# A change to a kernel

A Trainium2 kernel in raw Bass. Each change is traced through the code before it is run; then its result is given, and at the end why.

## The inputs

From the reference program:

~~~python
D_MODEL = 1024
BATCH = 1
SEQ = 512
DEPTH = 1
HEAD_DIM = 64
N_MIX_HEADS = D_MODEL // HEAD_DIM
HEADS_PER_MIXER = N_MIX_HEADS // 4
GROUP_WIDTH = HEADS_PER_MIXER * HEAD_DIM
Q_BLOCK = 128
MOBA_BLOCK = 256
MOBA_TOPK = 3
MLA_Q_RANK = D_MODEL // 4
MLA_KV_RANK = D_MODEL // 8
MLA_NOPE = HEAD_DIM
MLA_ROPE = HEAD_DIM // 2
MLA_V = HEAD_DIM
ROPE_THETA = 10000.0
DILATED_BRANCHES = ((128, 1), (512, 4), (2048, 16))
SWA_WINDOW = 128
SWA_KV_HEADS = 2
SWA_KV_WIDTH = SWA_KV_HEADS * HEAD_DIM
D_FF = 4 * D_MODEL
EPS = 1e-6
NEG = -1e30
COL_WIDTHS = (GROUP_WIDTH, GROUP_WIDTH, GROUP_WIDTH,
              MLA_Q_RANK, MLA_KV_RANK, MLA_ROPE,
              GROUP_WIDTH, GROUP_WIDTH, GROUP_WIDTH,
              GROUP_WIDTH, SWA_KV_WIDTH, SWA_KV_WIDTH)
IN_COLS = sum(COL_WIDTHS)
DEPTH_2 = 2
GRID_W = 64
CTX_LEN = 256
N_MIXERS = 4
NEG_INF = -1e30
F32 = jnp.float32
HY_ORDER = 2
HY_SHORT = 3
HY_EMB = 33
HY_FFN = 64
HY_FAST_DECAY = 0.3
HY_SLOW_DECAY = 1.5
SW_HQ = 16
def setup_inputs(seed=0):
    out = dict(first_inputs(seed))
    for name, value in second_inputs(seed + 1).items():
        if name != "x":
            out[name + "_2"] = value
    return out
def setup_inputs(seed=0):
    import zlib
    import numpy as np
    out = dict(_drawn_inputs(seed))
    spreads = {}
    factors = {'moba_q_g': 8.0,
     'moba_k_g': 8.0,
     'mla_qlat_g': 6.769,
     'mla_kvlat_g': 4.285,
     'mla_q_g': 6.448,
     'mla_k_g': 6.579,
     'dil_q_g': 8.0,
     'dil_k_g': 8.0,
     'swa_q_g': 8.0,
     'swa_k_g': 8.0,
     'swa_sinks': 200.0,
     'group_out_g': 3.55,
     'mlp_norm_g': 3.678,
     'ctx_2': 4.925,
     'ada_b_2': 3.053,
     'norm1_w_2': 8.0,
     'norm2_w_2': 40.684,
     'final_norm_w_2': 24.833,
     'hy_b_in_2': 7.391,
     'hy_short_b_2': 6.934,
     'hy_ffn_b1_2': 3.607,
     'hy_sin_freq_2': 8.0,
     'hy_b_out_2': 64.0,
     'sw_sink_2': 8.0,
     'c_ctx_2': 2.953}
    for name, (base, spread) in spreads.items():
        noise = np.random.default_rng([zlib.crc32(name.encode()), seed]).standard_normal(out[name].shape)
        drawn = base * np.exp(spread * noise) if base else spread * noise
        out[name] = jnp.asarray(drawn.astype(out[name].dtype))
    for name, factor in factors.items():
        out[name] = (out[name] * factor).astype(out[name].dtype)
    return out
~~~

## The kernel

This version passes the check below. Parts that the changes do not touch are left out, as marked.

~~~python
from contextlib import ExitStack
import numpy as np
import concourse.bass as bass
from concourse import mybir
ALU = mybir.AluOpType
ACT = mybir.ActivationFunctionType
F32 = mybir.dt.float32
F32R = mybir.dt.float32r
AX_X = mybir.AxisListType.X
P = 128
D = 1024
KD = D // P
SEQ = 512
CTX = 256
TOK = SEQ + CTX
LT, CT = SEQ // P, CTX // P
# ... lines 17 to 19 left out
HD = 64
IN_COLS = 2464
HEADS = 4
MLA_DIM = 96
N_EXP = 16
CAP_L, CAP_C = 2 * SEQ // N_EXP, 2 * CTX // N_EXP
NS = 3
# ... lines 27 to 34 left out
VEC_ROWS = [
# ... lines 36 to 48 left out
        self.handle = handle
        self.base = 0
    def at(self, n):
        return n + self.base
class Link:
    def __init__(self, eng, signal, start=0):
        self.eng, self.counter, self.start, self.n = eng, signal, start, 0
# ... lines 56 to 62 left out
        self.core, self.name = core, f"{name}{core.stages}"
        self.mem = ExitStack()
        self.used = []
    def sb(self, name, shape, dt=F32):
        return self.mem.enter_context(self.core.nc.sbuf_tensor(f"{self.name}_{name}", shape, dt))
    def ps(self, name, banks=1):
        return self.mem.enter_context(self.core.nc.psum_tensor(f"{self.name}_{name}", [P, banks * 512], F32))
    def counter(self, name, total):
        s = self.core.counter(name)
        self.used.append((s, total))
        return s
# ... lines 74 to 81 left out
class Core:
    def __init__(self, nc, ins, consts, ctx):
        self.nc, self.ins, self.consts, self.ctx = nc, ins, consts, ctx
        self.counters = {}
        self.stages = 0
        sb = lambda n, s: ctx.enter_context(nc.sbuf_tensor(n, s, F32))
# ... lines 88 to 95 left out
        self.freed = self.counter("ring_freed")
        self.chunks = []
        self.issued = 0
        self.reserved = 0
        self.used = 0
    def counter(self, name):
        if name not in self.counters:
            self.counters[name] = Counter(self.ctx.enter_context(self.nc.semaphore(name)))
        return self.counters[name]
    def col(self, name, i=0, n=None):
        at, size = VEC_AT[name]
        return self.vec[:, at + i:at + i + (size - i if n is None else n)]
    def slot(self, n):
        return self.ring[n % NS]
# ... lines 110 to 116 left out
        for dst, src in place(self.slot(n)):
# ... lines 118 to 137 left out
def by_k(slot, width=CW, k=KD):
    return slot[:, 0:k * width].rearrange("p (k n) -> p k n", k=k)
MOD_CHUNKS = 24
def modulation_stage(core):
    nc = core.nc
    n0 = core.used
    Q = 4
    with Stage(core, "mod") as st:
# ... lines 146 to 160 left out
        with st.run() as block:
# ... lines 162 to 187 left out
            def _(pe):
# ... lines 189 to 197 left out
                for r in range(MOD_CHUNKS):
# ... lines 199 to 201 left out
                    for k in range(KD):
                        q = slice(32 * (k % Q), 32 * (k % Q + 1))
                        last = nc.tensor.matmul(pr[r % 2][q, :], c_cols[:, k, :], by_k(core.slot(n0 + r))[:, k, :], start=(k < Q), stop=(k >= KD - Q),
                                                tile_position=(0, 32 * (k % Q)))
# ... lines 206 to 220 left out
def norm_stage(core, name, streams, dst=None):
    nc = core.nc
    x, h = core.x, core.h
    with Stage(core, name) as st:
# ... lines 225 to 230 left out
        odd = st.sb("odd", [P, 2, width])
# ... lines 232 to 287 left out
def product_stage(core, name, widths, tokens, tiles, move, by, take, then=None):
# ... lines 289 to 396 left out
def residual_stage(core, name, gate=None):
# ... lines 398 to 417 left out
def down_stage(core, u):
# ... lines 419 to 424 left out
    with Stage(core, "down") as st:
# ... lines 426 to 435 left out
        def raw(n):
            f, half = n // 2, n % 2
            return by_k(core.slot(n0 + f // 4), D, 4)[:, f % 4, half * CW:(half + 1) * CW]
        with st.run() as block:
# ... lines 440 to 449 left out
            def _(pe):
                for n in range(pieces):
                    f, half = n // 2, n % 2
# ... lines 453 to 462 left out
            def _(act):
                for n in range(pieces):
                    f, half = n // 2, n % 2
# ... lines 466 to 475 left out
            def _(dve):
                for n in range(pieces):
                    f, half = n // 2, n % 2
# ... lines 479 to 482 left out
                    nc.vector.tensor_tensor(w_lo[:, n % B, :], raw(n), w_hi[:, n % B, :], ALU.subtract).then_inc(w_low.handle, 1)
# ... lines 484 to 486 left out
def rms_rows(nc, act, squares, x, scratch, signal):
    nc.scalar.activation(scratch, x, ACT.Square).then_inc(signal.handle, 1)
# ... lines 489 to 501 left out
        at, offs = 0, []
        for _, heads, _ in spans:
# ... lines 504 to 535 left out
def mla_stage(core, cols, q, kf, ukv):
    nc, ins = core.nc, core.ins
    with Stage(core, "mla") as st:
# ... lines 539 to 542 left out
        lat = st.sb("lat", [P, 3, SEQ])
# ... lines 544 to 547 left out
        pl = [st.ps(f"pl{i}") for i in range(3)]
# ... lines 549 to 563 left out
        with st.run() as block:
# ... lines 565 to 573 left out
            def _(pe):
# ... lines 575 to 580 left out
                for t in range(LT):
# ... lines 582 to 587 left out
                    nc.tensor.matmul(pk[t % 2][:], lat[:, 2, t * P:(t + 1) * P], uk[:], start=True, stop=True).then_inc(up_k.handle, 1)
            @block.scalar
            def _(act):
                for t in range(LT):
                    act.wait_ge(up_k.handle, up_k.at(t + 1))
                    nc.scalar.copy(ukv[:, t, :], pk[t % 2][:]).then_inc(k_kept.handle, 1)
# ... lines 594 to 601 left out
            def _(pool):
                for t in range(LT):
                    pool.wait_ge(k_kept.handle, k_kept.at(t + 1))
                    nc.gpsimd.tensor_copy(kf[:, t, :, 0:HD], ukv[:, t, :].rearrange("p (h w) -> p h w", h=HEADS)[:, :, 0:HD]).then_inc(k_built.handle, 1)
                    nc.gpsimd.tensor_copy(kf[:, t, :, HD:MLA_DIM], cols[:, t, B_KR:B_KR + 32].unsqueeze(1).to_broadcast([P, HEADS, 32])).then_inc(k_built.handle, 1)
            @block.vector
            def _(dve):
                link = Link(dve, chain)
                for j, g in enumerate((core.col("mla_qlat_g", 0, 1), core.col("mla_qlat_g", 1, 1), core.col("mla_kvlat_g"))):
                    dve.wait_ge(turned.handle, turned.at(j + 1))
                    nc.vector.tensor_scalar(lat[:, j, :], pl[j][:], g, None, ALU.mult).then_inc(lat_kept.handle, 1)
# ... lines 613 to 622 left out
                for i, v in enumerate((q, kf)):
                    flat = v[:].rearrange("p t h w -> p (t h) w")
# ... lines 625 to 635 left out
def turn_heads_stage(core, name, jobs, zero=(), extra=None):
    nc = core.nc
    with Stage(core, name) as st:
        bank = [st.ps(f"bank{i}", 2) for i in range(4)]
# ... lines 640 to 643 left out
        with st.run() as block:
# ... lines 645 to 662 left out
            def _(act):
                if extra is not None:
                    act.wait_ge(loaded.handle, loaded.at(16 * extra(None, None)))
                for i, (src, tiles, w, dst, gain, scale) in enumerate(jobs):
                    if by[i] == "act":
                        act.wait_ge(turned.handle, turned.at(i + 1))
                        nc.scalar.activation(dst, bank[i % 4][0:w, 0:tiles * P], ACT.Copy, scale=scale if gain is None else gain).then_inc(kept["act"].handle, 1)
# ... lines 670 to 682 left out
def attention_stage(core, name, turns, per, dim, q_tiles, keys, q, k_of, v_of, bias_of, out_of, sink_of=None):
# ... lines 684 to 688 left out
    with Stage(core, name) as st:
# ... lines 690 to 720 left out
        with st.run() as block:
# ... lines 722 to 770 left out
            def _(dve):
                def bias(it, g):
# ... lines 773 to 778 left out
                    for b, (k0, n, bs) in enumerate(pieces[i]):
                        src = ps_s[g % 2][:, b * 512:b * 512 + n]
# ... lines 781 to 808 left out
            def _(act):
# ... lines 810 to 817 left out
                def turn_of_heads(it):
                    exp(it, 0)
                    for g in range(steps):
# ... lines 821 to 825 left out
                        nc.scalar.copy(pt[:, g % 2, 0:n], ps_t[g % nt][:, 0:n]).then_inc(copied.handle, 1)
                run(act, turn_of_heads)
def group_norm_stage(core, o):
    nc = core.nc
    G, W = 4, 256
# ... lines 831 to 834 left out
        bank = [st.ps(f"bank{i}") for i in range(2)]
# ... lines 836 to 875 left out
def turn_tokens_stage(core, name, src, dst, tiles):
    nc = core.nc
    with Stage(core, name) as st:
        bank = [st.ps(f"bank{i}") for i in range(4)]
# ... lines 880 to 882 left out
        with st.run() as block:
# ... lines 884 to 892 left out
            def _(act):
                for i, (t, j) in enumerate(todo):
                    if i % 2 == 0:
                        act.wait_ge(turned.handle, turned.at(i + 1))
                        nc.scalar.copy(dst[:, t, j * 512:(j + 1) * 512], bank[i % 4][:]).then_inc(kept[0].handle, 1)
# ... lines 898 to 903 left out
def first_block(core):
    nc, ins = core.nc, core.ins
    norm_stage(core, "norm_a", [(0, SEQ, core.col("attn_norm_g"), None, None)])
    with Stage(core, "mixers") as mx:
        cols = mx.sb("cols", [P, LT, IN_COLS])
# ... lines 909 to 918 left out
        for g, (name, dim) in enumerate((("moba", HD), ("mla", MLA_DIM), ("dil", HD), ("swa", HD))):
            with Stage(core, f"g_{name}") as gs:
# ... lines 921 to 938 left out
                for hd in range(HEADS):
                    for dst, at, heads, j in ((qT, (A_Q, 0, C_Q, D_Q)[g], HEADS, 0), (kT, (A_K, 0, C_K, D_K)[g], kv, 1)):
                        if hd >= heads:
                            continue
                        if name == "mla":
                            src = lambda t, v=(q96, k96)[j], hd=hd: v[:, t, hd, :]
                            jobs.append((src, LT, dim, dst[0:dim, hd, :], None, float(dim) ** -0.5 if j == 0 else 1.0))
                        else:
                            src = lambda t, c=at + hd * HD: cols[:, t, c:c + HD]
# ... lines 948 to 971 left out
QC = 256
TURNS = D // QC
# ... lines 974 to 982 left out
def hyena_stage(core, gate):
# ... lines 984 to 986 left out
    with Stage(core, "hyena") as st:
# ... lines 988 to 1007 left out
        lat = [st.ps(f"lat{i}") for i in range(2)]
        ctx = [st.ps(f"ctx{i}") for i in range(2)]
# ... lines 1010 to 1032 left out
        gated = st.counter("hy_gated", 2 * TURNS)
# ... lines 1034 to 1040 left out
        def flat(v):
            return v.rearrange("p f n -> p (f n)")
        with st.run() as block:
# ... lines 1044 to 1046 left out
            def _(sp):
                core.used = n0 + 3 * TURNS
                for dst, src in ((net_z, core.consts["filter_z"]), (net_w1[:], ins["hy_ffn_w1_2"]), (net_w2[:], ins["hy_ffn_w2_2"]),
                                 (net_col[:, 0:1], ins["hy_ffn_b1_2"].unsqueeze(1)), (net_col[:, 1:2], ins["hy_ffn_b2_2"].unsqueeze(1)),
                                 (net_col[:, 2:3], ins["hy_sin_freq_2"][0].unsqueeze(1)), (net_col[:, 3:4], ins["hy_sin_freq_2"][1].unsqueeze(1))):
                    sp.dma_start(dst, src).then_inc(net_loaded.handle, 16)
# ... lines 1053 to 1064 left out
            def _(pe):
# ... lines 1066 to 1149 left out
                def turn(it):
# ... lines 1151 to 1154 left out
                    for o in range(2):
                        if o == 0:
                            pe.wait_ge(convolved.handle, it * NP + convolved.at(2))
                        else:
                            pe.wait_ge(gated.handle, it * 2 + gated.at(1))
# ... lines 1160 to 1178 left out
                    pe.wait_ge(gated.handle, it * 2 + gated.at(2))
# ... lines 1180 to 1190 left out
            def await_item(eng, it, what, n):
# ... lines 1192 to 1195 left out
            def _(pool):
# ... lines 1197 to 1200 left out
                pool.sem_inc(core.freed.handle, 1)
                pool.wait_ge(ip_done.handle, ip_done.at(6))
                pool.sem_inc(core.freed.handle, 1)
# ... lines 1204 to 1210 left out
                with pool.Fori(0, TURNS - 1) as it:
                    multiply(it, 0)
                    await_item(pool, it, "proj", 3)
                    pool.sem_inc(core.freed.handle, 1)
                    multiply(it, 1)
                    pool.wait_ge(convolved.handle, it * NP + convolved.at(2 * NP))
                    pool.sem_inc(core.freed.handle, 1)
                    await_item(pool, it, "out", KD - 1)
                    pool.sem_inc(core.freed.handle, 1)
# ... lines 1220 to 1222 left out
                pool.sem_inc(core.freed.handle, 1)
            @block.scalar
            def _(act):
                def keep_even(it, m0, e0):
                    for s in range(6):
                        act.wait_ge(sp_done.handle, it * SP + sp_done.at(m0 + s + 1))
                        act.wait_ge(sp_free.handle, it * SP + sp_free.at(m0 + s - 2 + 1 + 4))
                        nc.scalar.copy(even[:, s % 2, :], spec[(m0 + s) % 4][:, 0:QC]).then_inc(even_kept.handle, 1)
# ... lines 1231 to 1254 left out
                for i in range(NP):
# ... lines 1256 to 1259 left out
                    if i in (1, 3):
                        layer = i // 2
                        act.wait_ge(net_reduced.handle, net_reduced.at(layer + 1))
                        nc.scalar.activation((net_h1, h2[:])[layer], net_arg, ACT.Sin).then_inc(net_bent.handle, 1)
# ... lines 1264 to 1267 left out
            def _(dve):
                def combine(it, link, m0, e0, dst):
                    for a in range(2):
                        for f in range(3):
# ... lines 1272 to 1275 left out
                            odd = spec[m % 4][:, QC:2 * QC]
# ... lines 1277 to 1282 left out
                def make_taps(it, link, o):
                    for t in range(6):
# ... lines 1285 to 1288 left out
                        nc.vector.tensor_tensor(taps[:, 1, t, :], t1[:, 0:QC], t1[:, QC:2 * QC], ALU.subtract).then_inc(taps_made.handle, 1)
                        dve.wait_ge(taps_made.handle, it * 12 + taps_made.at(6 * o + t + 1))
                def products(it, link, o):
# ... lines 1292 to 1308 left out
                    nc.vector.tensor_tensor(flat(pq[:, 1, 1]), lo[1], hi[1], ALU.add).then_inc(combined.handle, 1)
                def gates(it, link, o):
                    for j in range(2):
                        i = await_item(dve, it, "back", 2 * o + j)
                        b = core.vec[:, bass.ds(it * 2 + (VEC_AT["hy_filter_bias_2"][0] + o * KD + j), 1)]
                        y = lambda tile, n: tile[:, 0:n].rearrange("p (a i) -> p a i", a=2)
                        nc.vector.scalar_tensor_tensor(out=y(t1[:], SEQ), in0=parity(u[:, j], 0, SEQ), scalar=b, in1=y(lat[i % 2][:], SEQ), op0=ALU.mult, op1=ALU.add)
                        ins_ = nc.vector.scalar_tensor_tensor(out=y(t2[:], CTX), in0=parity(u[:, j], CTX_AT, CTX), scalar=b, in1=y(ctx[i % 2][:], CTX), op0=ALU.mult, op1=ALU.add)
                        ins_.then_inc(ip_dve.handle, 1)
                        dve.wait_ge(ip_dve.handle, it * ND + ip_dve.at(2 * o + j + 1 + 2))
                        xo = u[:, 2 + 2 * o + j]
                        nc.vector.tensor_tensor(parity(u[:, j], 0, SEQ), y(t1[:], SEQ), parity(xo, 0, SEQ), ALU.mult)
                        last = nc.vector.tensor_tensor(parity(u[:, j], CTX_AT, CTX), y(t2[:], CTX), parity(xo, CTX_AT, CTX), ALU.mult)
                        if j == 0:
                            link(last)
                        else:
                            last.then_inc(gated.handle, 1)
                            dve.wait_ge(gated.handle, it * 2 + gated.at(o + 1))
# ... lines 1327 to 1335 left out
                for layer in range(2):
                    dve.wait_ge(net_done.handle, net_done.at(layer + 1))
# ... lines 1338 to 1346 left out
                    dve.wait_ge(net_bent.handle, net_bent.at(layer + 1))
# ... lines 1348 to 1359 left out
                def turn(it):
# ... lines 1361 to 1368 left out
                    for o in range(2):
# ... lines 1370 to 1375 left out
                        gates(it, link, o)
                    for j in range(KD):
                        i = await_item(dve, it, "out", j)
                        dve.wait_ge(ip_dve.handle, it * ND + ip_dve.at(4 + j + 2))
                        nc.vector.scalar_tensor_tensor(out=x[:, j, 0:SEQ], in0=lat[i % 2][:], scalar=gate[0][:, j:j + 1], in1=x[:, j, 0:SEQ], op0=ALU.mult, op1=ALU.add)
                        nc.vector.scalar_tensor_tensor(out=x[:, j, SEQ:TOK], in0=ctx[i % 2][:, 0:CTX], scalar=gate[1][:, j:j + 1], in1=x[:, j, SEQ:TOK], op0=ALU.mult, op1=ALU.add).then_inc(ip_dve.handle, 1)
# ... lines 1382 to 1384 left out
                turn(TURNS - 1)
                assert links == [LINKS_PER_TURN] * 2, links
# ... lines 1387 to 1393 stand in the diff
    E = N_EXP
# ... lines 1395 to 1408 stand in the diff
        top = st.sb("top", [P, tiles])
        total = st.sb("total", [P, tiles])
# ... lines 1411 to 1421 stand in the diff
        bank = [st.ps(f"bank{i}") for i in range(4)]
        halves = [(t, j) for t in range(tiles) for j in range(2)]
# ... lines 1424 to 1436 left out
        picked = st.counter("route_picked", 1)
        gathers = [(d, c, "l") for d in range(KD) for c in range(2)] + ([(d, 0, "c") for d in range(KD)] if ctx else [])
# ... lines 1439 to 1445 stand in the diff
        chain = st.counter("route_chain", 0)
        spans = [(0, SEQ, CAP_L)] + ([(SEQ, CTX, CAP_C)] if ctx else [])
        n_links = []
        with st.run() as block:
            @block.sync
            def _(sp):
                sp.dma_start(router[:], ins["moe_router_2"][layer].rearrange("(k p) e -> p k e", p=P)).then_inc(loaded.handle, 16)
                sp.dma_start(number[:], core.consts["slot_number"]).then_inc(loaded.handle, 16)
            @block.tensor
            def _(pe):
# ... lines 1456 to 1477 left out
                for t in range(tiles):
                    last = nc.tensor.transpose(pa[:, t * E:(t + 1) * E], pos[:, t * P:(t + 1) * P], core.ident[0:E, 0:E])
                last.then_inc(turned.handle, 1)
                pe.wait_ge(picked.handle, picked.at(1))
                pe.wait_ge(tok_split.handle, tok_split.at(2 * LT))
                pe.wait_ge(tok_kept.handle, tok_kept.at(len(halves)))
                for i, (d, c, s) in enumerate(gathers):
                    if i >= 4:
                        pe.wait_ge(kept[i % 2].handle, kept[i % 2].at((i - 4) // 2 + 1))
                    tt = range(LT) if s == "l" else range(CT)
                    for t in tt:
                        rhs = pick_l[:, t, 8 * c:8 * c + 8, :] if s == "l" else pick_c[:, t]
                        parts = (tok_hi[:, t], tok_lo[:, t]) if s == "l" else (tok_ctx[t],)
                        for n, part in enumerate(parts):
# ... lines 1492 to 1505 stand in the diff
                d, c, s = gathers[i]
                if s == "l":
                    return xe_l[:, 8 * c:8 * c + 8, d, :], bank[i % 4][:].rearrange("p (e s) -> p e s", s=CAP_L)
                return xe_c[:, :, d, :], bank[i % 4][:].rearrange("p (e s) -> p e s", s=CAP_C)
            @block.scalar
            def _(act):
                for i, (t, j) in enumerate(halves):
                    if i == 3:
                        act.wait_ge(shifted.handle, shifted.at(1))
                        nc.scalar.activation(aff[:], aff[:], ACT.Exp).then_inc(raised.handle, 1)
                    act.wait_ge(tok_turned.handle, tok_turned.at(i + 1))
                    dst = tok_hi[:, t] if t < LT else tok_ctx[t - LT]
                    nc.scalar.copy(dst[:, j * 512:(j + 1) * 512], bank[i % 4][:]).then_inc(tok_kept.handle, 1)
                for i in range(0, ng, 2):
# ... lines 1520 to 1525 stand in the diff
                    for i, (t, j) in list(enumerate(halves))[first:last]:
                        dve.wait_ge(tok_kept.handle, tok_kept.at(i + 1))
                        o = slice(j * 512, (j + 1) * 512)
                        nc.vector.tensor_tensor(tok_lo[:, t, o], bank[i % 4][:], tok_hi[:, t, o], ALU.subtract).then_inc(tok_split.handle, 1)
                link = Link(dve, chain)
                dve.wait_ge(scored.handle, scored.at(1))
                nc.vector.tensor_copy(rows, pr[0:E, 0:cols]).then_inc(scores_kept.handle, 1)
                dve.wait_ge(scores_turned.handle, scores_turned.at(1))
                logits = pl[:, 0:tiles * E].rearrange("p (t e) -> p t e", e=E)
                link(nc.vector.tensor_reduce(top[:], logits, AX_X, ALU.max))
                nc.vector.tensor_tensor(aff[:], logits, top[:].unsqueeze(2).to_broadcast([P, tiles, E]), ALU.subtract).then_inc(shifted.handle, 1)
# ... lines 1537 to 1539 left out
                nc.vector.tensor_tensor(aff[:], aff[:], total[:].unsqueeze(2).to_broadcast([P, tiles, E]), ALU.mult).then_inc(softmaxed.handle, 1)
# ... lines 1541 to 1544 left out
                for c0, n, cap in spans:
                    src = rows
                    for _r in range(cap // 8):
                        link(nc.vector.max(best[:], src[:, c0:c0 + n]))
                        link(nc.vector.match_replace(work[:, c0:c0 + n], best[:], src[:, c0:c0 + n], -1.0))
                        src = work
                link(nc.vector.tensor_scalar(sel, work, 0.0, None, ALU.is_lt))
                for c0, n, cap in spans:
                    last = nc.vector.tensor_tensor_scan(pos[:, c0:c0 + n], one[:, 0:n], sel[:, c0:c0 + n], 0.0, ALU.mult, ALU.add)
                link(last)
                nc.vector.tensor_tensor(pos, pos, sel, ALU.mult).then_inc(placed.handle, 1)
                low(3, 2 * LT)
# ... lines 1557 to 1580 stand in the diff
                    nc.vector.tensor_copy(dst, bank[i % 4][:, 0:SEQ if s == "l" else CTX]).then_inc(spread_kept.handle, 1)
                n_links.append(link.n)
        st.used = [(s, n) if s is not chain else (chain, n_links[0]) for s, n in st.used]
GU_CHUNKS, DOWN_CHUNKS = 4, 2
FF_E = 1024
FH, FQ = 512, 256
EXPERT_ORDER = []
for _e in range(N_EXP):
    EXPERT_ORDER += [("gu", _e, _i) for _i in range(GU_CHUNKS)]
    if _e:
        EXPERT_ORDER += [("down", _e - 1, _i) for _i in range(DOWN_CHUNKS)]
EXPERT_ORDER += [("down", N_EXP - 1, _i) for _i in range(DOWN_CHUNKS)]
# ... lines 1593 to 1597 left out
def scatter_plan(ctx, spare, more):
    plan, ready = [], []
    last = len(EXPERT_ORDER) - 1
    owner = {}
    def bank(banks):
        b = min(banks, key=lambda b: owner.get(b, -1))
        owner[b] = len(plan)
        return b
    for n, (what, e, i) in enumerate(EXPERT_ORDER):
# ... lines 1607 to 1609 left out
        if what == "down" and i == DOWN_CHUNKS - 1:
            if e % 2 == 1:
                ready += [(2, ("l", e // 2, d)) for d in range(KD)]
            if ctx and e % 4 == 3:
                ready += [(2, ("c", e // 4, d)) for d in range(KD)]
# ... lines 1615 to 1621 stand in the diff
    E = N_EXP
    at = {item: n for n, item in enumerate(EXPERT_ORDER)}
    streams = ("l", "c") if ctx else ("l",)
    with Stage(core, "experts") as st:
        act_l = st.sb("act_l", [P, FH])
        hid_l = st.sb("hid_l", [P, FH])
        turn_l = st.sb("turn_l", [P, 4, 2, CAP_L])
        if ctx:
            act_c = st.sb("act_c", [P, FQ])
# ... lines 1631 to 1637 stand in the diff
            banks, spare, more = [st.ps("psc"), pg_l, pu_l, pg_c, pu_c], [0], [1, 2, 3, 4]
        else:
            banks, spare, more = [st.ps(f"psc{i}") for i in range(3)] + [pg_l, pu_l], [0, 1, 2], [3, 4]
        plan = scatter_plan(ctx, spare, more)
        place = {item[1:4]: m for m, item in enumerate(plan)}
        silu_done = {s: st.counter(f"ex_silu_done_{s}", E) for s in streams}
        hid_made = {s: st.counter(f"ex_hid_made_{s}", E) for s in streams}
# ... lines 1645 to 1650 stand in the diff
            eng.wait_ge(core.freed.handle, n0 + at[item] + 1)
        def scattered_of(s, group):
            return scattered.at(place[s, group, KD - 1] + 1)
        with st.run() as block:
            @block.sync
            def _(sp):
                core.reserved = 0
                core.used = n0 + len(EXPERT_ORDER)
                core.stream(sp, core.used)
            @block.tensor
# ... lines 1661 to 1689 stand in the diff
                        pe.wait_ge(turn_kept[streams[-1]].handle, turn_kept[streams[-1]].at(e))
                    for c in range(4):
                        last = nc.tensor.transpose(pt[:, c * P:(c + 1) * P], hid_l[:, c * P:(c + 1) * P], core.ident[:])
                    last.then_inc(turned["l"].handle, 1)
                def turn_ctx(e):
                    pe.wait_ge(hid_made["c"].handle, hid_made["c"].at(e + 1))
                    pe.wait_ge(turn_kept["l"].handle, turn_kept["l"].at(e + 1))
                    for c in range(2):
                        last = nc.tensor.transpose(pt[:, c * P:(c + 1) * P], hid_c[:, c * P:(c + 1) * P], core.ident[:])
                    last.then_inc(turned["c"].handle, 1)
# ... lines 1700 to 1710 stand in the diff
                m = 0
                for n, (what, e, i) in enumerate(EXPERT_ORDER):
                    core.await_chunk(pe, n0 + n)
                    if what == "gu":
                        if i == 0 and e:
                            for s in streams:
                                pe.wait_ge(hid_made[s].handle, hid_made[s].at(e))
# ... lines 1718 to 1722 left out
                    else:
                        if i == 0:
                            if e == E - 1:
                                turn_lat(e)
                                if ctx:
                                    turn_ctx(e)
                            for s in streams:
# ... lines 1730 to 1735 stand in the diff
                        m += 1
            @block.scalar
            def _(act):
                def silu(e):
                    await_used(act, ("gu", e, GU_CHUNKS - 1))
                    if e:
                        act.wait_ge(hid_made["l"].handle, hid_made["l"].at(e))
                    nc.scalar.activation(act_l[:], pg_l[:], ACT.Silu).then_inc(silu_done["l"].handle, 1)
                    if ctx:
                        if e:
                            act.wait_ge(hid_made["c"].handle, hid_made["c"].at(e))
                        nc.scalar.activation(act_c[:], pg_c[:, 0:FQ], ACT.Silu).then_inc(silu_done["c"].handle, 1)
                def keep_turned(e):
                    act.wait_ge(turned["l"].handle, turned["l"].at(e + 1))
                    nc.scalar.copy(turn_l[:].rearrange("p c h s -> p (c h s)"), pt[:]).then_inc(turn_kept["l"].handle, 1)
                    if ctx:
                        act.wait_ge(turned["c"].handle, turned["c"].at(e + 1))
# ... lines 1753 to 1763 stand in the diff
                        rows = slice((e % 4) * CAP_C, (e % 4 + 1) * CAP_C)
                        for q in range(4):
                            last = nc.scalar.copy(y_c[rows, e // 4 % 2, FQ * q:FQ * (q + 1)], py_c[CAP_C * q:CAP_C * (q + 1), 0:FQ])
                        last.then_inc(y_kept["c"].handle, 1)
                for e in range(E):
# ... lines 1769 to 1772 left out
                keep_y(E - 1)
            @block.vector
            def _(dve):
                def product(e):
                    for s in streams:
                        a, u, v = (act_l[:], pu_l[:], hid_l[:]) if s == "l" else (act_c[:], pu_c[:, 0:FQ], hid_c[:])
# ... lines 1779 to 1785 stand in the diff
                        dve.wait_ge(added.handle, added.at(m - KD + 1))
                    c0, n, j = (0, SEQ, 0) if s == "l" else (SEQ, CTX, 1)
                    nc.vector.scalar_tensor_tensor(out=x[:, d, c0:c0 + n], in0=banks[bank][:, 0:n], scalar=gate[j][:, d:d + 1], in1=x[:, d, c0:c0 + n],
                                                   op0=ALU.mult, op1=ALU.add).then_inc(added.handle, 1)
                m = 0
# ... lines 1791 to 1808 stand in the diff
    with Stage(core, "axial") as st:
        rope = st.sb("rope", [P, 2, LT, 32])
# ... lines 1811 to 1841 left out
def attention_layer(core, gate):
    nc, ins = core.nc, core.ins
    KV, REP, W = 4, 4, 1536
    with Stage(core, "swa2") as st:
        cols = st.sb("cols", [P, LT + CT, W])
        lat, both = list(range(LT)), list(range(LT + CT))
# ... lines 1848 to 1885 left out
def second_block(core, out, debug):
    def mod(layer, i, s):
        at = layer * 48 + i * KD
        return core.mod[:, at:at + KD, s]
    def streams(layer, gain, i, both):
        g = lambda: core.col(gain, layer * KD, KD)
        lat = [(0, SEQ, g(), mod(layer, i + 1, 0), mod(layer, i, 0))]
# ... lines 1893 to 1909 left out
        core = Core(nc, ins, consts, ctx)
# ... lines 1911 to 1924 left out
def constants():
# ... lines 1926 to 1946 left out
    for name, L in (("l", SEQ), ("c", CTX)):
# ... lines 1948 to 1954 left out
        both = np.stack([window, window], axis=1)
        both[0, 1, :] = 0.0
        win_all.append(both[order].reshape(-1, P, 2, D).transpose(1, 0, 2, 3))
        half = L // 2
        freq = np.arange(half) + 0.5
        pos = [np.arange(0, L, 2), np.arange(1, L, 2)]
# ... lines 1961 to 1998 left out
def pack_vectors(inputs):
    cols = [np.asarray(inputs[name], np.float32).reshape(-1, P) for rows in VEC_ROWS for name, _ in rows]
    packed = np.zeros((P, 3 * P), np.float32)
    for (name, _), part in zip((row for rows in VEC_ROWS for row in rows), cols):
        at, n = VEC_AT[name]
        packed[:, at:at + n] = part.T
    return packed
def pack(inputs):
    flat = lambda parts: np.concatenate([np.ascontiguousarray(p).reshape(-1) for p in parts])
# ... lines 2008 to 2045 left out
~~~

## The check

Each version is built for the chip and then run in the instruction-level simulator with its race detector on. The run must end, and the outputs must be finite and agree with the reference within bounds. A version can fail by a data race, a semaphore race, a deadlock, NaN or inf, wrong values, a read of memory that it has not written, or a refusal by the build. The simulator fills memory that was never written with NaN and refuses most reads of bytes that still belong to an earlier tile. The race detector takes semaphore waits and drains, with what follows from them, as order. Queue order serves between TensorE's matmuls and transposes, except in the row-tile case below; on another engine it does not order a compute instruction's write after an earlier compute instruction's read, whatever the distance. It also counts as data races, when nothing orders them, two engines on one PSUM bank and 32-partition quadrant, reads included; two matmuls from different row tiles of one tiling mode into one bank and quadrant; and two Pool instructions in which different Q7 cores both read or both write the same 16 partitions, the cores being counted from each operand's start partition. A wait on an engine's compute instruction covers its earlier compute instructions. Most reads of SBUF or PSUM bytes last written under another tensor's name are refused, padding included.

## Change 1, to the kernel above

~~~diff
--- before.py
+++ after.py
@@ -1387,7 +1387,7 @@
                 links[:] = [n_pre + TURNS * LINKS_PER_TURN]
         st.used = [(s, n) if s is not chain else (chain, links[0]) for s, n in st.used]
 LINKS_PER_TURN = 2 * (6 + 4 + 2 + 1) + 12
-def route_stage(core, layer, ctx, xe_l, xe_c, sp_l, sp_c):
+def route_stage(core, layer, ctx, xe_l, xe_c, sp_l, sp_c, gate_rows):
     nc, ins = core.nc, core.ins
     tiles = LT + (CT if ctx else 0)
     cols = tiles * P
@@ -1395,14 +1395,15 @@
     with Stage(core, "route") as st:
         tok_hi = st.sb("tok_hi", [P, LT, D], F32R)
         tok_lo = st.sb("tok_lo", [P, LT, D], F32R)
-        flat = sp_l[:].rearrange("p j n -> p (j n)")
+        with nc.sbuf_tensor(f"{st.name}_scratch", [E, 3 * cols + SEQ], F32) as scratch:
+            rows, work, pos = (scratch[:, i * cols:(i + 1) * cols] for i in range(3))
+            one = scratch[:, 3 * cols:3 * cols + SEQ]
+        pick_l = st.sb("pick_l", [P, LT, E, CAP_L], F32R)
+        assert core.reserved == (1 if ctx else 0)
         if ctx:
-            rows, work, pos = (flat[0:E, i * cols:(i + 1) * cols] for i in range(3))
-            one = flat[0:E, 3 * cols:3 * cols + SEQ]
-            tok_ctx = [flat[:, 3 * cols + SEQ:3 * cols + SEQ + D], sp_c[:].rearrange("p j n -> p (j n)")]
-        else:
-            rows, work, pos = (st.sb(n, [E, cols])[:] for n in ("rows", "work", "pos"))
-            one = st.sb("one", [E, SEQ])[:]
+            lent = core.slot(core.used + NS - 1)
+            tok_ctx = [lent[:, i * D:(i + 1) * D] for i in range(CT)]
+            pick_c = lent[:, CT * D:CT * D + CT * E * CAP_C].rearrange("p (t e s) -> p t e s", t=CT, e=E)
         router = st.sb("router", [P, KD, E])
         number = st.sb("number", [P, CAP_L])
         aff = st.sb("aff", [P, tiles, E])
@@ -1411,11 +1412,6 @@
         best = st.sb("best", [E, 8])
         sel = rows
         at = st.sb("at", [P, tiles, E])
-        pick_l = st.sb("pick_l", [P, LT, E, CAP_L], F32R)
-        assert core.reserved == (1 if ctx else 0)
-        gated_l = (core.slot(core.used + NS - 1)[:] if ctx else core.h[:].rearrange("p k n -> p (k n)")[:, 0:LT * E * CAP_L]).rearrange(
-            "p (t e s) -> p t e s", t=LT, e=E)
-        pick_c = st.sb("pick_c", [P, CT, E, CAP_C]) if ctx else None
         pl = st.ps("logits")
         pr = st.ps("by_expert", 2)
         pa = st.ps("places")
@@ -1439,7 +1435,9 @@
         ng = len(gathers)
         gathered = st.counter("route_gathered", ng)
         kept = [st.counter("route_kept_act", ng // 2), st.counter("route_kept_dve", ng // 2)]
-        gated = st.counter("route_gated", 2 if ctx else 1)
+        gated = st.counter("route_gated", 1) if ctx else None
+        gates_found = st.counter("route_gates_found", 1)
+        gates_kept = st.counter("route_gates_kept", 4)
         scatters = [("l", j) for j in range(E // 2)] + ([("c", j) for j in range(E // 4)] if ctx else [])
         spread = st.counter("route_spread", len(scatters))
         spread_kept = st.counter("route_spread_kept", len(scatters))
@@ -1492,14 +1490,20 @@
                             last = nc.tensor.matmul(bank[i % 4][:], part[:, d * P:(d + 1) * P], rhs.rearrange("p e s -> p (e s)"),
                                                     start=(t == 0 and n == 0), stop=(t == tt[-1] and n == len(parts) - 1))
                     last.then_inc(gathered.handle, 1)
-                pe.wait_ge(gated.handle, gated.at(2 if ctx else 1))
+                for j in range(E // 2):
+                    for t in range(LT):
+                        last = nc.tensor.matmul(pl[:, 2 * j:2 * j + 2], pick_l[:, t, 2 * j:2 * j + 2, :].rearrange("p e s -> p (e s)").bitcast(F32), aff[:, t, 2 * j:2 * j + 2],
+                                                start=(t == 0), stop=(t == LT - 1))
+                last.then_inc(gates_found.handle, 1)
+                if ctx:
+                    pe.wait_ge(gated.handle, gated.at(1))
                 for i in (0, 1):
                     pe.wait_ge(kept[i].handle, kept[i].at(ng // 2))
                 for i, (s, j) in enumerate(scatters):
                     if i >= 4:
                         pe.wait_ge(spread_kept.handle, spread_kept.at(i - 3))
                     for t in range(LT if s == "l" else CT):
-                        src = gated_l[:, t, 2 * j:2 * j + 2, :] if s == "l" else pick_c[:, t, 4 * j:4 * j + 4, :]
+                        src = pick_l[:, t, 2 * j:2 * j + 2, :].bitcast(F32) if s == "l" else pick_c[:, t, 4 * j:4 * j + 4, :]
                         last = nc.tensor.transpose(bank[i % 4][:, t * P:(t + 1) * P], src.rearrange("p e s -> p (e s)"), core.ident[:])
                     last.then_inc(spread.handle, 1)
             def keep(i):
@@ -1520,6 +1524,11 @@
                     act.wait_ge(gathered.handle, gathered.at(i + 1))
                     dst, src = keep(i)
                     nc.scalar.copy(dst, src).then_inc(kept[0].handle, 1)
+                act.wait_ge(gates_found.handle, gates_found.at(1))
+                for odd in range(2):
+                    for half in range(2):
+                        nc.scalar.copy(gate_rows[64 * half:64 * half + 64, :].rearrange("p (j o) -> p o j", o=2)[:, odd, :],
+                                       pl[64 * odd:64 * odd + 64, 0:E].rearrange("p (j o) -> p o j", o=2)[:, odd, :]).then_inc(gates_kept.handle, 1)
             @block.vector
             def _(dve):
                 def low(first, last):
@@ -1557,24 +1566,20 @@
                 dve.wait_ge(turned.handle, turned.at(1))
                 link(nc.vector.tensor_copy(at[:], pa[:, 0:tiles * E].rearrange("p (t e) -> p t e", e=E)))
                 dve.wait_ge(loaded.handle, loaded.at(32))
-                sets = [(pick_l[:, t], gated_l[:, t], t, CAP_L) for t in range(LT)] + ([(pick_c[:, t], pick_c[:, t], LT + t, CAP_C) for t in range(CT)] if ctx else [])
-                for v, _, t, cap in sets:
+                sets = [(pick_l[:, t], t, CAP_L) for t in range(LT)] + ([(pick_c[:, t], LT + t, CAP_C) for t in range(CT)] if ctx else [])
+                for v, t, cap in sets:
                     last = nc.vector.tensor_tensor(v, number[:, 0:cap].unsqueeze(1).to_broadcast([P, E, cap]),
                                                    at[:, t, :].unsqueeze(2).to_broadcast([P, E, cap]), ALU.is_equal)
                 last.then_inc(picked.handle, 1)
-                dve.wait_ge(picked.handle, picked.at(1))
-                def gates(some):
-                    for v, g, t, cap in some:
-                        last = nc.vector.tensor_tensor(g, v, aff[:, t, :].unsqueeze(2).to_broadcast([P, E, cap]), ALU.mult)
-                    last.then_inc(gated.handle, 1)
-                gates(sets[:LT])
                 for i in range(1, ng, 2):
                     dve.wait_ge(gathered.handle, gathered.at(i + 1))
                     dst, src = keep(i)
                     nc.vector.tensor_copy(dst, src).then_inc(kept[1].handle, 1)
                 if ctx:
                     dve.wait_ge(gathered.handle, gathered.at(ng))
-                    gates(sets[LT:])
+                    for v, t, cap in sets[LT:]:
+                        last = nc.vector.tensor_tensor(v, v, aff[:, t, :].unsqueeze(2).to_broadcast([P, E, cap]), ALU.mult)
+                    last.then_inc(gated.handle, 1)
                 for i, (s, j) in enumerate(scatters):
                     dve.wait_ge(spread.handle, spread.at(i + 1))
                     dst = sp_l[:, j, :] if s == "l" else sp_c[:, j, :]
@@ -1615,7 +1620,7 @@
     for _, item in ready:
         plan.append((last, *item, bank(spare + more)))
     return plan
-def experts_stage(core, layer, ctx, xe_l, xe_c, sp_l, sp_c, gate):
+def experts_stage(core, layer, ctx, xe_l, xe_c, sp_l, sp_c, gate_rows, gate):
     nc = core.nc
     n0 = core.used
     x = core.x
@@ -1631,7 +1636,9 @@
             hid_c = st.sb("hid_c", [P, FQ])
             turn_c = st.sb("turn_c", [P, 2, 4, CAP_C])
             y_c = st.sb("y_c", [P, 2, D])
-        y_l = core.h[:].rearrange("p k n -> p (k n)")[:, N_EXP * KD * CAP_C:].rearrange("p (j d) -> p j d", j=2)
+        y_whole = st.sb("y_whole", [P, FH], F32R)
+        y_high = st.sb("y_high", [P, 2, D], F32R)
+        y_low = st.sb("y_low", [P, 2, D], F32R)
         pg_l, pu_l, py_l, pt = st.ps("pg_l"), st.ps("pu_l"), st.ps("py_l"), st.ps("pt")
         if ctx:
             pg_c, pu_c, py_c = st.ps("pg_c"), st.ps("pu_c"), st.ps("py_c")
@@ -1645,6 +1652,8 @@
         turned = {s: st.counter(f"ex_turned_{s}", E) for s in streams}
         turn_kept = {s: st.counter(f"ex_turn_kept_{s}", E) for s in streams}
         y_kept = {s: st.counter(f"ex_y_kept_{s}", E) for s in streams}
+        y_seen = st.counter("ex_y_seen", E)
+        y_rested = st.counter("ex_y_rested", E)
         scattered = st.counter("ex_scattered", len(plan))
         added = st.counter("ex_added", len(plan))
         def await_used(eng, item):
@@ -1661,29 +1670,47 @@
             def _(pe):
                 def gate_up(e, i):
                     w = core.slot(n0 + at["gu", e, i])[:].rearrange("p (k m n) -> p k m n", k=2, m=2)
-                    for kk in range(2):
-                        k = 2 * i + kk
-                        for m in range(2):
+                    some = [(kk, m) for kk in range(2) for m in range(2)]
+                    def lat():
+                        for kk, m in some:
+                            k = 2 * i + kk
                             for half in range(2):
                                 last = nc.tensor.matmul((pg_l, pu_l)[m][64 * half:64 * half + 64, :], xe_l[:, e, k, :], w[:, kk, m, FH * half:FH * (half + 1)],
                                                         start=(k == 0), stop=(k == KD - 1), tile_position=(0, 64 * half))
-                            if ctx:
-                                for q in range(4):
-                                    last = nc.tensor.matmul((pg_c, pu_c)[m][32 * q:32 * q + 32, 0:FQ], xe_c[:, e, k, :], w[:, kk, m, FQ * q:FQ * (q + 1)],
-                                                            start=(k == 0), stop=(k == KD - 1), tile_position=(0, 32 * q))
-                    last.then_inc(core.freed.handle, 1)
+                        return last
+                    def context():
+                        for kk, m in some:
+                            k = 2 * i + kk
+                            for q in range(4):
+                                last = nc.tensor.matmul((pg_c, pu_c)[m][32 * q:32 * q + 32, 0:FQ], xe_c[:, e, k, :], w[:, kk, m, FQ * q:FQ * (q + 1)],
+                                                        start=(k == 0), stop=(k == KD - 1), tile_position=(0, 32 * q))
+                        return last
+                    in_turn(i, lat, context).then_inc(core.freed.handle, 1)
                 def down(e, i):
                     w = by_k(core.slot(n0 + at["down", e, i]), D, 4)
-                    for c in range(4):
-                        f = 4 * i + c
-                        for half in range(2):
-                            last = nc.tensor.matmul(py_l[64 * half:64 * half + 64, :], turn_l[:, c, i, :], w[:, c, FH * half:FH * (half + 1)],
-                                                    start=(f == 0), stop=(f == KD - 1), tile_position=(0, 64 * half))
-                        if ctx:
+                    def lat():
+                        for c in range(4):
+                            f = 4 * i + c
+                            for half in range(2):
+                                last = nc.tensor.matmul(py_l[64 * half:64 * half + 64, :], turn_l[:, c, i, :], w[:, c, FH * half:FH * (half + 1)],
+                                                        start=(f == 0), stop=(f == KD - 1), tile_position=(0, 64 * half))
+                        return last
+                    def context():
+                        for c in range(4):
+                            f = 4 * i + c
                             for q in range(4):
                                 last = nc.tensor.matmul(py_c[32 * q:32 * q + 32, 0:FQ], turn_c[:, f % 2, f // 2, :], w[:, c, FQ * q:FQ * (q + 1)],
                                                         start=(f == 0), stop=(f == KD - 1), tile_position=(0, 32 * q))
-                    last.then_inc(core.freed.handle, 1)
+                        return last
+                    in_turn(i, lat, context).then_inc(core.freed.handle, 1)
+                def in_turn(i, lat, context):
+                    if not ctx:
+                        return lat()
+                    if i % 2:
+                        context()
+                        return lat()
+                    lat()
+                    return context()
                 def turn_lat(e):
                     pe.wait_ge(hid_made["l"].handle, hid_made["l"].at(e + 1))
                     if e:
@@ -1700,11 +1727,15 @@
                 def scatter(m, s, group, d, bank):
                     if d == 0:
                         pe.wait_ge(y_kept[s].handle, y_kept[s].at((2 if s == "l" else 4) * (group + 1)))
+                        if s == "l":
+                            pe.wait_ge(y_rested.handle, y_rested.at(2 * (group + 1)))
                     before = [j for j in range(m) if plan[j][4] == bank]
                     if before:
                         pe.wait_ge(added.handle, added.at(before[-1] + 1))
                     if s == "l":
-                        last = nc.tensor.matmul(banks[bank][:], y_l[:, group % 2, d * P:(d + 1) * P], sp_l[:, group, :], start=True, stop=True)
+                        for part in (y_high, y_low):
+                            last = nc.tensor.matmul(banks[bank][:], part[:, group % 2, d * P:(d + 1) * P], sp_l[:, group, :].bitcast(F32R),
+                                                    start=(part is y_high), stop=(part is y_low))
                     else:
                         last = nc.tensor.matmul(banks[bank][:, 0:CTX], y_c[:, group % 2, d * P:(d + 1) * P], sp_c[:, group, :], start=True, stop=True)
                     last.then_inc(scattered.handle, 1)
@@ -1730,6 +1761,8 @@
                                 pe.wait_ge(turn_kept[s].handle, turn_kept[s].at(e + 1))
                                 if e:
                                     pe.wait_ge(y_kept[s].handle, y_kept[s].at(e))
+                            if e:
+                                pe.wait_ge(y_rested.handle, y_rested.at(e))
                         down(e, i)
                     while m < len(plan) and plan[m][0] == n:
                         scatter(m, *plan[m][1:])
@@ -1753,11 +1786,15 @@
                         nc.scalar.copy(turn_c[:].rearrange("p c q s -> p (c q s)"), pt[:, 0:FQ]).then_inc(turn_kept["c"].handle, 1)
                 def keep_y(e):
                     await_used(act, ("down", e, DOWN_CHUNKS - 1))
+                    if e:
+                        act.wait_ge(y_rested.handle, y_rested.at(e))
+                    nc.scalar.copy(y_whole[:], py_l[:]).then_inc(y_seen.handle, 1)
+                    act.wait_ge(y_seen.handle, y_seen.at(e + 1))
                     if e >= 4:
                         act.wait_ge(scattered.handle, scattered_of("l", e // 2 - 2))
                     rows = slice((e % 2) * CAP_L, (e % 2 + 1) * CAP_L)
-                    nc.scalar.copy(y_l[rows, e // 2 % 2, 0:FH], py_l[0:CAP_L, :])
-                    nc.scalar.copy(y_l[rows, e // 2 % 2, FH:D], py_l[CAP_L:P, :]).then_inc(y_kept["l"].handle, 1)
+                    nc.scalar.copy(y_high[rows, e // 2 % 2, 0:FH], y_whole[0:CAP_L, :])
+                    nc.scalar.copy(y_high[rows, e // 2 % 2, FH:D], y_whole[CAP_L:P, :]).then_inc(y_kept["l"].handle, 1)
                     if ctx:
                         if e >= 8:
                             act.wait_ge(scattered.handle, scattered_of("c", e // 4 - 2))
@@ -1779,7 +1816,19 @@
                         dve.wait_ge(silu_done[s].handle, silu_done[s].at(e + 1))
                         if e:
                             dve.wait_ge(turned[s].handle, turned[s].at(e))
-                        nc.vector.tensor_tensor(v, a, u, ALU.mult).then_inc(hid_made[s].handle, 1)
+                        if s == "l":
+                            nc.vector.scalar_tensor_tensor(out=v, in0=a, scalar=gate_rows[:, e:e + 1], in1=u, op0=ALU.mult, op1=ALU.mult).then_inc(hid_made[s].handle, 1)
+                        else:
+                            nc.vector.tensor_tensor(v, a, u, ALU.mult).then_inc(hid_made[s].handle, 1)
+                def rest_of_y(e):
+                    dve.wait_ge(y_seen.handle, y_seen.at(e + 1))
+                    if e >= 4:
+                        dve.wait_ge(scattered.handle, scattered_of("l", e // 2 - 2))
+                    rows = slice((e % 2) * CAP_L, (e % 2 + 1) * CAP_L)
+                    for half in range(2):
+                        part = slice(64 * half, 64 * half + 64)
+                        last = nc.vector.tensor_tensor(y_low[rows, e // 2 % 2, FH * half:FH * (half + 1)], py_l[part, :], y_whole[part, :], ALU.subtract)
+                    last.then_inc(y_rested.handle, 1)
                 def add(m, s, group, d, bank):
                     dve.wait_ge(scattered.handle, scattered.at(m + 1))
                     if m >= KD:
@@ -1791,18 +1840,21 @@
                 for n, (what, e, i) in enumerate(EXPERT_ORDER):
                     if what == "gu" and i == GU_CHUNKS - 1:
                         product(e)
+                    if what == "down" and i == DOWN_CHUNKS - 1:
+                        rest_of_y(e)
                     while m < len(plan) and plan[m][0] == n:
                         add(m, *plan[m][1:])
                         m += 1
 def moe(core, layer, ctx, gate):
     with Stage(core, "moe") as st:
         xe_l = st.sb("xe_l", [P, N_EXP, KD, CAP_L])
-        sp_l = st.sb("sp_l", [P, N_EXP // 2, SEQ])
+        sp_l = st.sb("sp_l", [P, N_EXP // 2, SEQ], F32R)
+        gate_rows = st.sb("gate_rows", [P, N_EXP])
         sp_c = st.sb("sp_c", [P, N_EXP // 4, CTX]) if ctx else None
         spare = core.h[:].rearrange("p k n -> p (k n)")[:, 0:N_EXP * KD * CAP_C]
         xe_c = spare.rearrange("p (e k s) -> p e k s", e=N_EXP, k=KD) if ctx else None
-        route_stage(core, layer, ctx, xe_l, xe_c, sp_l, sp_c)
-        experts_stage(core, layer, ctx, xe_l, xe_c, sp_l, sp_c, gate)
+        route_stage(core, layer, ctx, xe_l, xe_c, sp_l, sp_c, gate_rows)
+        experts_stage(core, layer, ctx, xe_l, xe_c, sp_l, sp_c, gate_rows, gate)
 def axial_rope_stage(core, cols):
     nc = core.nc
     H = 20
~~~

### Trace

1. Hunks in order.
- `route_stage` gains `gate_rows`.
- `rows`, `work`, `pos`, `one` move to `scratch`, whose `with` closes at once; `pick_l` is allocated next; `tok_ctx` and `pick_c` move into the ring slot `lent`.
- `gated_l` and the old `pick_c` tile go.
- Counters: `gated` is 1 and ctx only; `gates_found` (1) and `gates_kept` (4) are new.
- TensorE: new matmuls into `pl` from `pick_l` and `aff`; the scatter transposes read `pick_l`.
- ScalarE: four copies `pl` to `gate_rows`.
- VectorE: the wait on `picked` and the latent `gates` go.
- Experts: `y_whole`, `y_high`, `y_low` replace `y_l`; counters `y_seen`, `y_rested`; `gate_up` and `down` regrouped by `in_turn`; the scatter takes two matmuls; `keep_y`, `product` and the new `rest_of_y`.
- `moe`: `sp_l` becomes F32R; `gate_rows` is allocated.

2. `scratch` against `pick_l`. With ctx, cols = 768, so `scratch` is (2304 + 512) × 4 = 11264 bytes per partition; without, (1536 + 512) × 4 = 8192. `pick_l` is 4 × 16 × 64 × 4 = 16384 bytes and is allocated right after the release, so the overlap falls inside `pick_l`, and `router`, `number`, `aff` lie beyond. Is anything read under the wrong name? VectorE writes `rows` by `tensor_copy`, `work` by `match_replace` over every span, `pos` by the scan, all under `scratch`. The writer of `one` is left out. All four `pick_l[:, t]` are written by `is_equal` before `picked` is raised, and TensorE reads them after `picked.at(1)`. No scratch read follows.

3. Is the `pick_l` write ordered after the scratch reads? TensorE reads `pos` in the transposes ending in `last.then_inc(turned...)`. VectorE does `dve.wait_ge(turned.handle, turned.at(1))` before `is_equal`. The transposes need `placed` (wait left out, unchanged), raised by the last VectorE use of `pos` and `sel`, which covers the earlier ones. The reuse is ordered through `placed` and `turned`.

4. `lent`. `tok_ctx` takes columns 0 to 2047, `pick_c` 2048 to 3071 (2 × 16 × 32 = 1024). The old `gated_l` filled the slot as 4 × 16 × 64 = 4096, so it fits. ScalarE now writes it earlier, but `core.reserved == 1` holds the slot out of the stream; the stage entry code is left out. Both views are written before they are read: `tok_kept.at(len(halves))` and `picked.at(1)`.

5. Gate matmuls. For j = 0 the stationary operand is `pick_l[:, t, 0:2, :]`, 128 columns, the moving one `aff[:, t, 0:2]`, the output `pl[:, 0:2]`; j = 7 writes `pl[:, 14:16]`. Each group runs t = 0..3 to the end before the next `start` clears the bank's bits, and clearing leaves data. Does the write collide with VectorE's reads of `logits`? Those precede the instruction that raises `picked`, which TensorE has waited on; the same wait covers the final write of `aff`. Row (e, s), column e' holds the sum over tokens; `pl[64*odd:..., 2j+odd]` is the gate of expert 2j+odd per slot, copied into both halves of `gate_rows`, matching `pg_l`'s rows `64*half + s`. ScalarE waits `gates_found.at(1)`. Four copies match the total of 4.

6. Removed `dve.wait_ge(picked...)`. The remaining in-place multiply on `pick_c` follows `gathered.at(ng)`, which follows TensorE's wait on `picked`; the order survives through TensorE. Without ctx `gated` is None and both uses stand under `if ctx`.

7. Values. The gate now multiplies `hid_l` per slot row, and the down product is linear per row, so scattering with an ungated one-hot `sp_l` gives the same sum. Empty slots get gate 0. `y_high + y_low` restores `py_l`. In `rest_of_y`, `py_l[part]` is in PSUM and `y_whole[part]` in SBUF, one input each, same start partition.

8. `py_l` bank. In `keep_y(e)` ScalarE reads `py_l` once and raises `y_seen`; VectorE reads after `y_seen.at(e + 1)`. TensorE rewrites it in `down(e, 0)` after `y_kept.at(e)` and `y_rested.at(e)`. ScalarE rewrites `y_whole` after `y_rested.at(e)`. Its own reads of `y_whole` for e − 1 raise `y_kept["l"]` to e; TensorE waits for that before `down(e)`, and `await_used` brings it back. Is there a deadlock? After ("down", e, 1) VectorE runs `rest_of_y(e)` before the `add`s; it needs `keep_y(e)`, which needs `y_rested.at(e)`, already raised. TensorE's scatter waits `y_rested.at(2*(group+1))`, raised earlier in VectorE's order than the matching `add`. No cycle shows.

9. Reuse of `y_high` and `y_low`. The slot is `e // 2 % 2`: e = 0, 1 use slot 0, e = 2, 3 slot 1, e = 4, 5 slot 0 again, e = 14, 15 slot 1. Group g's scatter reads slot g % 2, so e = 4 overwrites rows 0..63 of what group 0 reads. The wait `scattered_of("l", e // 2 - 2)` at e = 4 names group 0's last scatter, at e = 15 group 5's, and group 5 is slot 1; group 6 is slot 0. The previous user of slot g % 2 is g − 2, so both engines' waits fit. Readers wait `y_kept` and `y_rested` at 2(g + 1), covering both row halves.

10. `in_turn`. Even i: latent then context; odd i: context then latent. `start=(k == 0)` falls at i = 0 and k rises within each bank. `freed` rides on the last matmul, and the Trainium skill, TensorE page, states that matmuls complete in program order. All tiles have row position 0.

11. Operand dtypes. The scatter uses F32R on both sides. The VectorE copy into F32R `sp_l` and ScalarE copies into F32R `y_whole` parallel the writes of `tok_hi`, but whether the builder accepts an F32R input to a ScalarE copy, or the `bitcast(F32)` operands with a 2-column fp32 matmul, the Trainium skill does not say. `y_whole` as second VectorE input has the form of the `tok_lo` subtraction. The `sp_l` copy waits on `spread`.

12. Space. Route shrinks: `pick_c` (4096 bytes) goes with ctx; the four row tiles go without; `gate_rows` adds 64 bytes. Experts grow by 2048 + 8192 + 8192 = 18432 bytes. The experts' printed tiles with ctx are 2048 × 3 + 1024 × 3 + 8192 = 17408, giving 35840, below the route's `tok_hi`, `tok_lo`, `pick_l` at 49152 under the same `moe` tiles. It fits.

13. Weighing. No certain fault follows from the printed lines. The riskiest new access is the `is_equal` write of `pick_l` over the bytes of `scratch`, closed by `dve.wait_ge(turned.handle, turned.at(1))`; next is the shared `py_l` bank, closed by the `y_seen` and `y_rested` waits. What stays open is the builder's handling of the released `scratch` and the F32R operands, and the left-out writer of `one`. The forecast is a pass.

Verdict before the run: it passes the check (chance of passing: 66 in 100).

### Result

The version passed the check. It also gave the right result on a Trainium2 chip.

## Why change 1 passed

A near version failed with a data race:

~~~text
PsumBankConflict: PSUM bank conflict (core 0): DVE READ(experts30_py_l) and the earlier Activation READ(experts30_py_l) both use PSUM bank 2, partitions 0-31, and nothing orders them: the earlier instruction is Activation instruction #764 and engine DVE is only synchronized with Activation instructions through #763.
Prior Instruction I-13721 : ACT TensorCopy out=[dt.float32r@experts30_y_high_set:[[2048, 64], [1, 512]]] in=[dt.float32@experts30_py_l_set:[[512, 64], [1, 512]]] 
[cut]
~~~

From that version to this one:

~~~diff
--- before.py
+++ after.py
@@ -1790,9 +1790,10 @@
                         act.wait_ge(y_rested.handle, y_rested.at(e))
                     nc.scalar.copy(y_whole[:], py_l[:]).then_inc(y_seen.handle, 1)
+                    act.wait_ge(y_seen.handle, y_seen.at(e + 1))
                     if e >= 4:
                         act.wait_ge(scattered.handle, scattered_of("l", e // 2 - 2))
                     rows = slice((e % 2) * CAP_L, (e % 2 + 1) * CAP_L)
-                    nc.scalar.copy(y_high[rows, e // 2 % 2, 0:FH], py_l[0:CAP_L, :])
-                    nc.scalar.copy(y_high[rows, e // 2 % 2, FH:D], py_l[CAP_L:P, :]).then_inc(y_kept["l"].handle, 1)
+                    nc.scalar.copy(y_high[rows, e // 2 % 2, 0:FH], y_whole[0:CAP_L, :])
+                    nc.scalar.copy(y_high[rows, e // 2 % 2, FH:D], y_whole[CAP_L:P, :]).then_inc(y_kept["l"].handle, 1)
                     if ctx:
                         if e >= 8:
~~~

The weak spot is the bank of `py_l`, which gains a second reader, VectorE's `rest_of_y`. The rule comes from the message and from the Trainium skill's PSUM page. Two engines on one bank and 32-partition quadrant need an order, read against read included, and on trn2 colliding readers mostly get wrong data.

Here ScalarE reads the bank once per expert, in `nc.scalar.copy(y_whole[:], py_l[:]).then_inc(y_seen.handle, 1)`. VectorE subtracts only after `dve.wait_ge(y_seen.handle, y_seen.at(e + 1))`. Both `y_high` copies read `y_whole` in SBUF, and `act.wait_ge(y_seen.handle, y_seen.at(e + 1))` orders that same-engine read after the write.

The near version filled `y_high` from `py_l[0:CAP_L, :]` and `py_l[CAP_L:P, :]` after `y_seen` was raised. The message names I-13721, a ScalarE copy of 64 partitions from `py_l` into `y_high`, on bank 2, partitions 0-31. It is Activation #764, and VectorE was synchronized only through #763, likely the `y_whole` copy. The VectorE read is likely the `half = 0` subtraction.

Before the change, ScalarE copied from `py_l` twice in the same way. That was safe because no printed VectorE instruction read that bank.

The trace in hindsight. Step 8 decided it: "ScalarE reads `py_l` once and raises `y_seen`; VectorE reads after". It omitted ScalarE's own wait on `y_seen` before reading `y_whole`. Step 13 ranked `py_l` second, but the near version failed there. No step examined `product` reading `gate_rows` with no printed wait on `gates_kept`; its wait on `silu_done`, raised by a later ScalarE compute instruction, gives that order.

Among the steps that rested on unseen lines are step 2 (placement after the released `scratch`, writer of `one`), step 3 (the `placed` wait), step 4 (stage entry) and step 8 (ScalarE's loop order). The pass and the chip result settle the doubts on F32R operands, `bitcast(F32)`, `scratch` and space.

To carry over. When a change gives a PSUM bank a reader on a second engine, list every earlier access of the first engine to that bank and quadrant and check that the new reader's wait covers the last of them. Reads against reads count.
